# A change to a kernel

A Trainium2 kernel in raw Bass for eight cores. Each change is traced through the code before it is run; then its result is given, and at the end why.

## The inputs

From the reference program:

~~~python
D_MODEL = 1024
BATCH = 8
SEQ = 2048
DEPTH = 1
DEC_BATCH = 128
DEC_SEQ = 1
EXPAND = 2
D_MIX = EXPAND * D_MODEL
W_A = D_MIX // 2
W_B = D_MIX - W_A
CONV_WIDTH = 31
B_HEADS = 8
B_HEAD_DIM = W_B // B_HEADS
CHUNK = 128
D_IN = 3 * W_A + 3 * W_B
EPS = 1e-6
def setup_inputs(seed: int = 0) -> dict:
    key = jax.random.key(seed)
    ks = jax.random.split(key, 16)
    f32 = jnp.float32
    x_prompt = jax.random.normal(ks[0], (BATCH, SEQ, D_MODEL), f32)
    x_sample = jax.random.normal(ks[1], (DEC_BATCH, DEC_SEQ, D_MODEL), f32)
    state_conv = 0.5 * jax.random.normal(ks[2], (DEPTH, DEC_BATCH, CONV_WIDTH - 1, W_A), f32)
    norm_g = 1.0 + 0.01 * jax.random.normal(ks[3], (DEPTH, D_MODEL), f32)
    w_in = jax.random.normal(ks[4], (DEPTH, D_MODEL, D_IN), f32) * D_MODEL ** -0.5
    conv_w = jax.random.normal(ks[5], (DEPTH, CONV_WIDTH, W_A), f32) * CONV_WIDTH ** -0.5
    conv_b = 0.01 * jax.random.normal(ks[6], (DEPTH, W_A), f32)
    a_ln_g = 1.0 + 0.01 * jax.random.normal(ks[7], (DEPTH, W_A), f32)
    a_ln_b = 0.01 * jax.random.normal(ks[8], (DEPTH, W_A), f32)
    b_ln_g = 1.0 + 0.01 * jax.random.normal(ks[9], (DEPTH, W_B), f32)
    b_ln_b = 0.01 * jax.random.normal(ks[10], (DEPTH, W_B), f32)
    w_s = jax.random.normal(ks[11], (DEPTH, B_HEADS, CHUNK, CHUNK), f32) * CHUNK ** -0.5
    b_s = 1.0 + 0.01 * jax.random.normal(ks[12], (DEPTH, B_HEADS, CHUNK), f32)
    w_out = jax.random.normal(ks[13], (DEPTH, D_MIX, D_MODEL), f32) * (0.5 * D_MIX ** -0.5)
    final_g = 1.0 + 0.01 * jax.random.normal(ks[14], (D_MODEL,), f32)
    return {"x_prompt": x_prompt, "x_sample": x_sample, "state_conv": state_conv,
            "norm_g": norm_g, "w_in": w_in, "conv_w": conv_w, "conv_b": conv_b,
            "a_ln_g": a_ln_g, "a_ln_b": a_ln_b, "b_ln_g": b_ln_g, "b_ln_b": b_ln_b,
            "w_s": w_s, "b_s": b_s, "w_out": w_out, "final_g": final_g}
~~~

## The kernel

This version passes the check below. Parts that the changes do not touch are left out, as marked.

~~~python
import numpy as np
from contextlib import ExitStack
import concourse.bass as bass
import concourse.mybir as mybir
from concourse.bass_utils import run_bass_kernel_spmd
F32 = mybir.dt.float32
BF16 = mybir.dt.bfloat16
AF = mybir.ActivationFunctionType
ALU = mybir.AluOpType
AX = mybir.AxisListType
D = 1024
DIN = 6144
CW = 31
EPS = 1e-6
N_CORES = 8
SEQ = 2048
NS = 16
NTOK = SEQ + NS
PH = 16
# ... lines 20 to 22 left out
class Pairs:
    def __init__(self, tiles):
# ... lines 25 to 27 left out
        self.of = {}
    def take(self, eng, key, *release):
        i = self.n % len(self.tiles)
        self.n += 1
        for sem, value in self.held[i]:
            eng.wait_ge(sem, value)
        self.held[i] = [release[j:j + 2] for j in range(0, len(release), 2)]
        self.of[key] = self.tiles[i]
        return self.tiles[i]
V_PE = [0, 1, 2, 3, 4, 5, 6, 7, 8, 9, 16, 10, 15, 11, 12, 13, 14]
V_ORDER = [0, 1, 2, 3, 4, 5, 6, 7, 8, 9, 10, 15, 16, 11, 12, 13, 14]
O_PE = [0, 1, 2, 3, 4, 5, 6, 7, 16, 8, 9, 10, 11, 12, 13, 14, 15]
O_ORDER = [0, 1, 2, 3, 4, 5, 6, 7, 8, 9, 16, 10, 11, 12, 13, 14, 15]
# ... lines 41 to 47 stand in the diff
def bf16_of(tile):
    return tile[:].bitcast(BF16)
def tile_of(n):
    return n * 128, (128 if n < 16 else NS)
def build_program():
# ... lines 53 to 66 left out
    fgB_d = din("fgB", [128, D])
# ... lines 68 to 70 left out
    y_d = dout("y", [SEQ, D])
# ... lines 72 to 77 left out
    with es:
        base = 8320
        place = {"at": base}
        def at(name, off, shape, dt):
            return nc.alloc_sbuf_tensor_at("s_" + name, list(shape), dt, offset=off)
# ... lines 83 to 87 left out
        def new(name, shape, dt=F32):
            n = 4 if dt == F32 else 2
            for s in shape[1:]:
                n *= s
            return at(name, region(n), shape, dt)
        def sem(name):
            return es.enter_context(nc.semaphore(name))
        r_xt = base
        xT = new("xT", [128, 8, NTOK], BF16)
        r2 = region(34816)
        r3 = region(32768)
        mixA = new("mixA", [128, 8, NTOK], BF16)
        r5 = region(33024)
        ring = new("ring", [128, 4, 8, 256], BF16)
        tb = region(12288)
        rl = region(4096)
        Cm = new("Cm", [128, 8, 128])
        wsT = new("wsT", [128, 8, 128], BF16)
        aS = new("aS", [NS, D])
        ident = new("ident", [128, 128], BF16)
        ones = new("ones", [128, 128], BF16)
        vec = new("vec", [128, 56])
        M8 = new("M8", [128, 8])
        mhalf = new("mhalf", [128, 16])
        coef = new("coef", [128, 16])
        sel = new("sel", [128, 4, 16], BF16)
        vnT = new("vnT", [128, 8, NS])
        slS = new("slS", [128, 8, NS], BF16)
        yt = new("yt", [128, 2, 8, 128], BF16)
        smx = new("smx", [128, 51])
# ... lines 118 to 124 stand in the diff
        vhat = at("vhat", r2, [128, 16, D], BF16)
        wst = at("wst", r3, [128, 4, 2048], F32)
        st = at("st", r3, [120, 2, D], F32)
# ... lines 128 to 130 left out
        WO = at("WO", r3, [128, 16, D], BF16)
        T = at("T", r5, [128, 2, 8, 8, LAGS], BF16)
        Wl = at("Wl", r5 + 12288, [128, 2, NG * LAGS], BF16)
        vW2 = at("vW2", r5 + 18432, [128, 2, 8, 256], BF16)
        cbB = at("cbB", r5 + 26720, [128, D], F32)
        slf = at("slf", r5 + 24768, [128, 8, NS], F32)
        yt2 = at("yt2", r5 + 28896, [128, 2, 8, 128], BF16)
        w30B = at("w30B", r5 + 22624, [NS, D], F32)
        YS = at("YS", r5 + 26720, [NS, D], BF16)
        mixB = at("mixB", r5, [128, 8, NTOK], BF16)
        xh = at("xh", tb, [128, 4, D], BF16)
        junk = at("junk", tb + 8192, [128, D], BF16)
# ... lines 143 to 151 left out
        aS4 = at("aS4", r3 + 31744, [128, 256], F32)
        vhatS = at("vhatS", tb + 8192, [NS, D], BF16)
        tS = at("tS", rl, [NS, D], F32)
# ... lines 155 to 160 stand in the diff
        ng, alg, alb, blg, blb, ws00, bs0 = (vec[:, 8 * i:8 * i + 8] for i in range(7))
        xss, xms, xr = smx[:, 0:17], smx[:, 17:34], smx[:, 34:51]
        vbn = smv[:, 0:204].rearrange("p (t k) -> p t k", k=12)
        vmv = smv[:, 204:238].rearrange("p (t k) -> p t k", k=2)
        vr, vnb = smv[:, 238:255], smv[:, 255:272]
        lbn = sml[:, 0:192].rearrange("p (t k) -> p t k", k=12)
# ... lines 167 to 173 stand in the diff
        d_ws = sem("d_ws")
        d_bs = sem("d_bs")
        d_xf = [sem("d_xf%d" % i) for i in range(8)]
# ... lines 177 to 197 left out
        d_yo = [sem("d_yo%d" % i) for i in range(4)]
# ... lines 199 to 208 left out
        pe_yts = sem("pe_yts")
        pe_o = sem("pe_o")
        pe_oh = sem("pe_oh")
        act_ss = sem("act_ss")
        act_xt = sem("act_xt")
        act_sg = sem("act_sg")
# ... lines 215 to 218 left out
        act_gb = sem("act_gb")
        act_nrm = sem("act_nrm")
        act_ln = sem("act_ln")
# ... lines 222 to 227 stand in the diff
        dve_xt = sem("dve_xt")
        dve_wc = sem("dve_wc")
        dve_cm = sem("dve_cm")
# ... lines 231 to 244 left out
        dve_mb = sem("dve_mb")
# ... lines 246 to 251 left out
        dve_slf = sem("dve_slf")
        dve_os = sem("dve_os")
        dve_ya = sem("dve_ya")
# ... lines 255 to 260 stand in the diff
        pool_x = sem("pool_x")
        pool_cs = sem("pool_cs")
# ... lines 263 to 266 left out
        pool_y = sem("pool_y")
        block = es.enter_context(nc.Block())
        @block.tensor
        def _(pe):
            def warm(n, i=3):
                for _ in range(n):
                    pe.matmul(out=pairs.tiles[i][:, 512:1024], lhsT=ones[:], rhs=ones[:, 0:1].broadcast_to([128, 512]),
                              start=True, stop=True)
            def x_transposes(p):
                col, n, t0, nt = PARTS[p]
                if nt == 2:
                    bk = bf16_of(pairs.take(pe, ("xt", p, 0), act_xt, p + 1, dve_xt, p + 1))
                    halves = [bk[:, 0:1024], bk[:, 1024:2048]]
                else:
                    halves = [bf16_of(pairs.take(pe, ("xt", p, 0), act_xt, p + 1)),
                              bf16_of(pairs.take(pe, ("xt", p, 1), dve_xt, p + 1))]
                if p == 0:
                    pe.wait_ge(pool_c, 2)
                for i in range(nt):
                    t = t0 + i
                    pe.wait_ge(dve_xh, t + 1)
                    for k in range(8):
                        c = (k % 4) * n + i * 128
                        ins = pe.transpose(out=halves[k // 4][:, c:c + 128], in_=xh[:, t % 4, k * 128:(k + 1) * 128],
                                           identity=ident[:])
                    ins.then_inc(pe_xt, 1)
            def x_transposes_sample():
                bk = bf16_of(pairs.take(pe, "xts", act_xt, 7))
                pe.wait_ge(dve_xh, 17)
                for k in range(8):
                    ins = pe.transpose(out=bk[:, k * 16:k * 16 + NS], in_=xh[0:NS, 0, k * 128:(k + 1) * 128],
                                       identity=ident[0:NS, 0:NS])
                ins.then_inc(pe_xt, 1)
            def feature_major(bk, s, col, n):
                for j in range(2):
                    for k in range(8):
                        ins = pe.matmul(out=bk[:, j * 512:j * 512 + n], lhsT=ring[:, s, k, j * 128:(j + 1) * 128],
                                        rhs=xT[:, k, col:col + n], start=(k == 0), stop=(k == 7))
                return ins
            def gate(s, p):
                i = G_ORDER.index((s, p))
                bk = pairs.take(pe, ("g", s, p), act_sg, i + 1)
                if p == 0:
                    pe.wait_ge(dve_wc, s + 1)
                if s == 0:
                    pe.wait_ge(act_xt, p + 1)
                    if p < 6:
                        pe.wait_ge(dve_xt, p + 1)
                feature_major(bk, s, PARTS[p][0], PARTS[p][1]).then_inc(pe_g, 1)
            def row_sums():
# ... lines 317 to 319 left out
                for half in range(2):
                    ins = pe.matmul(out=bk[:, half * 512:(half + 1) * 512], lhsT=ones[:],
                                    rhs=wsT[:, 4 * half:4 * half + 4, :].rearrange("p h t -> p (h t)"),
                                    start=True, stop=True)
                ins.then_inc(pe_rs, 1)
            def conv_in(c2, u):
# ... lines 326 to 333 left out
                if u == 8:
                    for k in range(8):
                        w = ring[:, s:s + 2, k, :] if c2 else vW2[:, :, k, :]
                        for j in range(4):
                            ins = pe.matmul(out=bk[32 * j:32 * j + NS, 0:128], lhsT=xT[:, k, SEQ:NTOK],
# ... lines 339 to 341 left out
                for j in range(2):
                    for k in range(8):
                        w = ring[:, s:s + 2, k, :] if c2 else vW2[:, :, k, :]
                        ins = pe.matmul(out=bk[:, j * 512:(j + 1) * 512], lhsT=xT[:, k, 2 * u + j:SEQ:PH], rhs=w,
                                        start=(k == 0), stop=(k == 7))
                ins.then_inc(pe_a, 1)
            def conv(c2, q):
# ... lines 349 to 354 left out
                for g in range(8):
                    for d in range(3):
                        ins = pe.matmul(out=bk[:, g * 128:(g + 1) * 128],
# ... lines 358 to 361 left out
            def v_tile(n):
                t = V_PE[n]
                if t == 16:
                    bk = pairs.take(pe, ("v", t), act_raw, 1)
                    for k in range(8):
                        for j in range(4):
                            w = ring[:, 2 + j, k, :] if j < 2 else vW2[:, j - 2, k, :]
                            ins = pe.matmul(out=bk[32 * j:32 * j + NS, 0:256], lhsT=xT[:, k, SEQ:NTOK], rhs=w,
# ... lines 370 to 378 left out
                for half in range(2):
                    for k in range(8):
                        w = ring[:, 2:4, k, :] if half == 0 else vW2[:, :, k, :]
                        ins = pe.matmul(out=bk[0:P, half * 512:(half + 1) * 512], lhsT=xT[:, k, col:col + P], rhs=w,
                                        start=(k == 0), stop=(k == 7))
                ins.then_inc(pe_v, 1)
            def v_transposes_sample():
                bk = bf16_of(pairs.take(pe, "vt", dve_vt, 1))
                pe.wait_ge(act_vh, V_ORDER.index(16) + 1)
                for h in range(8):
                    ins = pe.transpose(out=bk[:, h * 16:h * 16 + NS], in_=vhatS[0:NS, h * 128:(h + 1) * 128],
                                       identity=ident[0:NS, 0:NS])
                ins.then_inc(pe_vt, 1)
# ... lines 392 to 398 left out
            def spatial(h, j):
# ... lines 400 to 402 left out
                for i in range(8):
                    ins = pe.matmul(out=bk[:, i * 128:(i + 1) * 128], lhsT=vhat[:, 8 * j + i, h * 128:(h + 1) * 128],
                                    rhs=wsT[:, h, :], start=True, stop=True, skip_group_check=True)
                ins.then_inc(pe_gt, 1)
            def sample_conv():
# ... lines 408 to 410 left out
                for half in range(2):
                    for g in range(4):
                        ins = pe.matmul(out=bk[0:NS, half * 512:(half + 1) * 512], lhsT=sel[0:120, g, :],
                                        rhs=prod[:, g, half * 512:(half + 1) * 512], start=(g == 0), stop=(g == 3))
                ins.then_inc(pe_sc, 1)
            def y_transposes_sample():
                bk = bf16_of(pairs.take(pe, "yts", dve_slf, 1))
                pe.wait_ge(dve_sl, 5)
                for c in range(8):
                    ins = pe.transpose(out=bk[:, c * 16:c * 16 + NS], in_=YS[0:NS, c * 128:(c + 1) * 128],
                                       identity=ident[0:NS, 0:NS])
                ins.then_inc(pe_yts, 1)
            def out_proj(n):
                t = O_PE[n]
                if t == 16:
                    bk = pairs.take(pe, ("o", t), dve_os, 1)
                    for k in range(16):
                        m = mixA if k < 8 else mixB
                        for j in range(4):
                            ins = pe.matmul(out=bk[32 * j:32 * j + NS, 0:256], lhsT=m[:, k % 8, SEQ:NTOK],
                                            rhs=WO[:, k, 256 * j:256 * j + 256], start=(k == 0), stop=(k == 15))
                    ins.then_inc(pe_o, 1)
                    return
                col, P = tile_of(t)
                bk = pairs.take(pe, ("o", t), dve_ya, O_ORDER.index(t) + 1)
# ... lines 436 to 439 left out
                for half in range(2):
                    for k in range(16):
                        if n == 0 and half == 0 and k % 2 == 0:
                            pe.wait_ge(d_wo[k // 2], 16)
                        if half == 0 and k == 8:
                            pe.wait_ge(dve_mb, 36 + t // 4)
# ... lines 446 to 454 stand in the diff
            warm(8)
            gate(0, 0)
            warm(10)
            x_transposes(1)
# ... lines 459 to 480 stand in the diff
            x_transposes(5)
            gate(2, 4)
# ... lines 483 to 503 left out
            for h in range(8):
                for b in range(4):
# ... lines 506 to 520 stand in the diff
                P = tile_of(t)[1]
                act.wait_ge(d_xf[t % 8], 16 * (t // 8 + 1))
                if t:
                    act.wait_ge(act_ss, t)
                act.activation(out=junk[0:P, :], in_=xf[0:P, t % 8, :], func=AF.Square,
                               accum_out=xss[0:P, t:t + 1]).then_inc(act_ss, 1)
            def x_out(p):
                col, n, t0, nt = PARTS[p]
                act.wait_ge(pe_xt, t0 + nt)
                if p == 0:
                    act.wait_ge(d_vec, 16)
                bk = bf16_of(pairs.of["xt", p, 0])
                for k in range(4):
                    ins = act.activation(out=xT[:, k, col:col + n], in_=bk[:, k * n:(k + 1) * n], func=AF.Copy,
                                         scale=ng[:, k:k + 1])
                ins.then_inc(act_xt, 1)
            def x_out_sample():
                act.wait_ge(pe_xt, 17)
                bk = bf16_of(pairs.of["xts"])
                for k in range(8):
                    ins = act.activation(out=xT[:, k, SEQ:NTOK], in_=bk[:, k * 16:k * 16 + NS], func=AF.Copy,
                                         scale=ng[:, k:k + 1])
                ins.then_inc(act_xt, 1)
            def gate(s, p):
                col, n = PARTS[p][0:2]
                act.wait_ge(pe_g, G_ORDER.index((s, p)) + 1)
                act.activation(out=mixA[:, 2 * s:2 * s + 2, col:col + n],
                               in_=pairs.of["g", s, p][:].rearrange("p (a b) -> p a b", a=2)[:, :, 0:n],
                               func=AF.Silu).then_inc(act_sg, 1)
            def tanh(c2, u):
# ... lines 551 to 555 left out
                if u < 8:
                    act.activation(out=th[:, n % 2, :, :], in_=bk[:].rearrange("p (a b) -> p a b", a=2)[:, :, 0:256],
                                   func=AF.Tanh, scale=0.5).then_inc(act_th, 1)
                else:
                    act.activation(out=th[:, n % 2, 0, 0:64], in_=bk[:, 0:64], func=AF.Tanh, scale=0.5).then_inc(act_th, 1)
            def last_rows(j):
                act.wait_ge(d_csp, 32 * (6 + j))
                act.activation(out=rowsf[96:128, :, :].rearrange("q p (g c) -> q g p c", c=8),
                               in_=X[96:128, 1, 16 * j:16 * j + 16, :].rearrange("q g (p c) -> q g p c", c=8),
                               func=AF.Copy, scale=0.5).then_inc(act_cs, 1)
            def v_raw(n):
                act.wait_ge(dve_bn, 2 * n + 2)
                act.activation(out=vraw[:], in_=pairs.of["v", 15][:], func=AF.Copy).then_inc(act_raw, 1)
            def v_raw_sample():
# ... lines 570 to 572 left out
                act.activation(out=vS4[:], in_=pairs.of["v", 16][:, 0:256], func=AF.Copy).then_inc(act_raw, 1)
            def v_norm(n):
                t = V_ORDER[n]
                P = tile_of(t)[1]
# ... lines 577 to 590 left out
                act.activation(out=out, in_=pairs.of["v", t][:] if t < 16 else vrawS[:], func=AF.Identity, scale=vr[0:P, t:t + 1],
                               bias=vnb[0:P, t:t + 1]).then_inc(act_vh, 1)
            def head_gate(h, b):
# ... lines 594 to 600 left out
                act.activation(out=sgb[:, n % 2, 0:cols], in_=pairs.of["b", h, b][:, 0:cols],
                               func=AF.Silu).then_inc(act_gb, 1)
            def conv_norm(f):
                if f == 8:
                    act.wait_ge(dve_ln, 2)
                act.activation(out=Y[:, :, f, :], in_=Y[:, :, f, :], func=AF.Identity, scale=lr[:, f:f + 1],
                               bias=lnb[:, f:f + 1]).then_inc(act_nrm, 1)
            def ln_silu(i):
# ... lines 609 to 614 left out
                act.activation(out=sl[:, i % 2, :].rearrange("p (b f) -> p b f", f=8),
                               in_=turned[i % 2][c].rearrange("p f b -> p b f"), func=AF.Silu, scale=alg[:, c:c + 1],
                               bias=alb[:, c:c + 1]).then_inc(act_ln, 1)
            def ln_silu_sample():
                act.wait_ge(dve_slf, 2)
                act.activation(out=slS[:], in_=slf[:], func=AF.Silu).then_inc(act_lns, 1)
            def y_square_last():
# ... lines 622 to 631 stand in the diff
                if n:
                    act.wait_ge(act_ys, n)
                act.activation(out=yjunk[0:P, :], in_=yb[0:P, n % 4, :], func=AF.Square,
                               accum_out=yss[0:P, n:n + 1]).then_inc(act_ys, 1)
            act.dma_start(out=vec[:], in_=vec_d).then_inc(d_vec, 16)
            act.wait_ge(pool_c, 3)
            act.activation(out=yss[:, 0:1], in_=mhalf[:, 0:1], func=AF.Silu)
            mean_square(0)
            mean_square(1)
            x_out(0)
            mean_square(2)
# ... lines 643 to 675 stand in the diff
            gate(0, 4)
            mean_square(16)
            gate(1, 4)
            x_out(5)
# ... lines 680 to 699 left out
            for h in range(8):
                for b in range(4):
# ... lines 702 to 705 left out
                    if h == 1 and b == 0:
                        conv_norm(14)
                        conv_norm(15)
# ... lines 709 to 715 stand in the diff
                    conv_norm(12)
                    conv_norm(13)
# ... lines 718 to 725 stand in the diff
                P = tile_of(t)[1]
                dve.wait_ge(act_ss, t + 1)
                dve.tensor_scalar(out=xms[0:P, t:t + 1], in0=xss[0:P, t:t + 1], scalar1=1.0 / D, scalar2=EPS,
                                  op0=ALU.mult, op1=ALU.add).then_inc(dve_ms, 1)
            def x_apply(t):
                P = tile_of(t)[1]
# ... lines 732 to 734 left out
                dve.tensor_scalar(out=xh[0:P, t % 4, :], in0=xf[0:P, t % 8, :], scalar1=xr[0:P, t:t + 1], scalar2=None,
                                  op0=ALU.mult).then_inc(dve_xh, 1)
            def weight_cast(s):
                dve.wait_ge(d_wst[s], 16)
                dve.tensor_copy(out=ring[:, s, :, :].rearrange("p k j -> p (k j)"),
                                in_=wst[:, s, :]).then_inc(dve_wc, 1)
            def x_out(p):
                col, n, t0, nt = PARTS[p]
                dve.wait_ge(pe_xt, t0 + nt)
                if p == 0:
                    dve.wait_ge(d_vec, 16)
                bk = bf16_of(pairs.of["xt", p, 0])[:, 1024:2048] if nt == 2 else bf16_of(pairs.of["xt", p, 1])
                for k in range(4):
                    ins = dve.tensor_scalar(out=xT[:, 4 + k, col:col + n], in0=bk[:, k * n:(k + 1) * n],
                                            scalar1=ng[:, 4 + k:5 + k], scalar2=None, op0=ALU.mult)
                ins.then_inc(dve_xt, 1)
            def conv_in(c2, u):
# ... lines 752 to 761 left out
                if u == 8:
                    dve.scalar_tensor_tensor(out=aS4[:, 64 * c2:64 * (c2 + 1)], in0=th[:, n % 2, 0, 0:64], scalar=1.0,
                                             in1=bk[:, 64:128], op0=ALU.add, op1=ALU.mult).then_inc(dve_x, 1)
                    return
                for j in range(2):
                    p = 2 * u + j
                    dve.scalar_tensor_tensor(out=X[:, c2 % 2, :, p * 8:(p + 1) * 8],
                                             in0=th[:, n % 2, j, :].rearrange("p (g c) -> p g c", c=8), scalar=1.0,
                                             in1=bk[:, j * 512 + 256:(j + 1) * 512].rearrange("p (g c) -> p g c", c=8),
                                             op0=ALU.add, op1=ALU.mult).then_inc(dve_x, 1)
            def conv_matrix(i):
# ... lines 773 to 778 left out
                for c in range(8):
                    ins = dve.tensor_scalar(out=T[:, i % 2, :, c, :],
                                            in0=Wl[:, c2 % 2, q * n:(q + 1) * n].rearrange("p (g l) -> p g l", l=LAGS),
                                            scalar1=M8[:, c:c + 1], scalar2=None, op0=ALU.mult)
                ins.then_inc(dve_t, 1)
            def conv_out(i):
# ... lines 785 to 794 left out
                dve.tensor_tensor(out=Y[:, c // 128, :, j:j + 64].rearrange("p f (g c) -> p g f c", c=8),
                                  in0=pairs.of["cv", i][:].rearrange("p (g c f) -> p g f c", f=PH, c=8),
                                  in1=cbB[:, c:c + 64].rearrange("p (g c) -> p g c", c=8).unsqueeze(2)
                                  .broadcast_to([128, 8, PH, 8]), op=ALU.add).then_inc(dve_y, 1)
            def v_stats(n):
                t = V_ORDER[n]
                P = tile_of(t)[1]
# ... lines 802 to 829 left out
            def conv_norm_scale():
# ... lines 831 to 834 left out
                dve.tensor_scalar(out=lmv[:, :, 1], in0=lmv[:, :, 1], scalar1=EPS, scalar2=None,
                                  op0=ALU.add).then_inc(dve_ln, 1)
            def conv_norm_shift():
                dve.wait_ge(pool_l, 1)
                dve.scalar_tensor_tensor(out=lnb[:], in0=lmv[:, :, 0], scalar=-1.0, in1=lr[:], op0=ALU.mult,
                                         op1=ALU.mult).then_inc(dve_ln, 1)
                dve.wait_ge(dve_ln, 2)
            def conv_norm(f):
                dve.tensor_scalar(out=Y[:, :, f, :], in0=Y[:, :, f, :], scalar1=lr[:, f:f + 1], scalar2=lnb[:, f:f + 1],
                                  op0=ALU.mult, op1=ALU.add).then_inc(dve_nrm, 1)
            def head_u(h, b):
                n = h * 5 + b
                dve.wait_ge(act_gb, n + 1)
                if n >= 2:
                    dve.wait_ge(dve_mb, n - 1)
# ... lines 850 to 852 left out
                dve.tensor_tensor(out=ug[:, n % 2, 0:cols], in0=pairs.of["b", h, b][:, 512:512 + cols],
                                  in1=sgb[:, n % 2, 0:cols], op=ALU.mult).then_inc(dve_ug, 1)
            def spatial(h, b):
# ... lines 856 to 860 left out
                if i >= 2:
                    dve.wait_ge(dve_mb, (i - 2) // 4 * 5 + (i - 2) % 4 + 1)
                gk = pairs.of["gt", h, b // 2]
                dve.scalar_tensor_tensor(
# ... lines 865 to 867 left out
                    op0=ALU.mult, op1=ALU.add).then_inc(dve_tm, 1)
            def head_mix(h, b):
                n, i = h * 5 + b, h * 4 + b
                dve.wait_ge(dve_ug, n + 1)
                if b < 4:
                    dve.wait_ge(dve_tm, i + 1)
                    dve.tensor_tensor(out=mixB[:, h, 512 * b:512 * (b + 1)], in0=tm[:, i % 2, :], in1=ug[:, n % 2, :],
                                      op=ALU.mult).then_inc(dve_mb, 1)
                else:
                    if h == 0:
                        dve.wait_ge(dve_vt, 2)
                    dve.tensor_tensor(out=mixB[:, h, SEQ:NTOK], in0=vnT[:, h, :], in1=ug[:, n % 2, 0:NS],
                                      op=ALU.mult).then_inc(dve_mb, 1)
            def sample_products(g):
# ... lines 882 to 884 left out
                dve.tensor_tensor(out=prod[:, g, :], in0=st[:, g % 2, :], in1=cw30[:], op=ALU.mult).then_inc(dve_pr, 1)
            def sample_taps():
# ... lines 887 to 889 left out
                dve.tensor_tensor(out=tS[:], in0=pairs.of["sc"][0:NS, :], in1=cbB[0:NS, :], op=ALU.add).then_inc(dve_sc, 1)
            def sample_last_tap():
                dve.wait_ge(d_w30, 16)
                dve.wait_ge(d_as, 64)
                dve.tensor_tensor(out=w30B[:], in0=w30B[:], in1=aS[:], op=ALU.mult).then_inc(dve_lt, 1)
                dve.wait_ge(dve_lt, 1)
                dve.tensor_tensor(out=w30B[:], in0=w30B[:], in1=tS[:], op=ALU.add).then_inc(dve_lt, 1)
            def sample_norm_scale():
                dve.wait_ge(dve_lt, 2)
                for half in range(2):
                    dve.bn_stats(out=sms[0:NS, 6 * half:6 * half + 6],
                                 in_=w30B[:, half * 512:(half + 1) * 512]).then_inc(dve_sl, 1)
# ... lines 902 to 904 left out
                dve.tensor_scalar(out=sms[0:NS, 13:14], in0=sms[0:NS, 13:14], scalar1=EPS, scalar2=None,
                                  op0=ALU.add).then_inc(dve_sl, 1)
            def sample_norm():
# ... lines 908 to 913 stand in the diff
                    i = 2 * c + half
                    dve.wait_ge(act_ln, i + 1)
                    dve.tensor_tensor(out=m[:, :, 8 * half:8 * half + 8],
                                      in0=sl[:, half, :].rearrange("p (b f) -> p b f", f=8),
                                      in1=m[:, :, 8 * half:8 * half + 8], op=ALU.mult).then_inc(dve_ma, 1)
            def y_add(n):
                P = tile_of(O_ORDER[n])[1]
                t = O_ORDER[n]
                if t < 16:
                    dve.wait_ge(pe_o, O_PE.index(t) + 1)
# ... lines 924 to 926 left out
                dve.tensor_tensor(out=yb[0:P, n % 4, :], in0=pairs.of["o", t][:] if t < 16 else oS[:],
                                  in1=yb[0:P, n % 4, :], op=ALU.add).then_inc(dve_ya, 1)
            def y_sample_out():
                dve.wait_ge(pe_o, O_PE.index(16) + 1)
                dve.tensor_copy(out=oS4[:], in_=pairs.of["o", 16][:, 0:256]).then_inc(dve_os, 1)
            def y_last():
                bk = pairs.of["o", 15]
                dve.wait_ge(pe_oh, 1)
# ... lines 935 to 954 stand in the diff
                dve.tensor_scalar(out=yms[0:P, n:n + 1], in0=yss[0:P, n:n + 1], scalar1=1.0 / D, scalar2=EPS,
                                  op0=ALU.mult, op1=ALU.add).then_inc(dve_ym, 1)
            def y_apply(n):
                P = tile_of(O_ORDER[n])[1]
                dve.wait_ge(pool_y, n + 1)
                if n == 0:
                    dve.wait_ge(d_fg, 16)
                dve.scalar_tensor_tensor(out=yb[0:P, n % 4, :], in0=yb[0:P, n % 4, :], scalar=yr[0:P, n:n + 1],
                                         in1=fgB[0:P, :], op0=ALU.mult, op1=ALU.mult).then_inc(dve_yf, 1)
            for t in range(2):
                x_scale(t)
                x_apply(t)
            weight_cast(0)
            x_out(0)
            for t in (2, 3):
                x_scale(t)
# ... lines 971 to 982 stand in the diff
            x_out(3)
            dve.wait_ge(pool_c, 2)
            dve.tensor_reduce(out=M8[:], in_=ident[:].rearrange("p (j c) -> p c j", c=8), axis=AX.X,
                              op=ALU.add).then_inc(dve_c, 1)
            dve.wait_ge(dve_c, 1)
            dve.tensor_scalar(out=M8[:], in0=M8[:], scalar1=0.5, scalar2=None, op0=ALU.mult).then_inc(dve_c, 1)
            dve.tensor_tensor(out=coef[:, 0:8], in0=ws00, in1=blg, op=ALU.mult).then_inc(dve_c, 1)
            dve.tensor_tensor(out=coef[:, 8:16], in0=ws00, in1=blb, op=ALU.mult).then_inc(dve_c, 1)
# ... lines 991 to 998 stand in the diff
            x_apply(16)
            for g in range(4):
# ... lines 1001 to 1005 left out
            for h in range(8):
                dve.scalar_tensor_tensor(out=Cm[:, h, :], in0=pairs.of["rs"][:, h * 128:(h + 1) * 128],
                                         scalar=blb[:, h:h + 1], in1=Cm[:, h, :], op0=ALU.mult,
                                         op1=ALU.add).then_inc(dve_cm, 1)
# ... lines 1010 to 1021 left out
            dve.tensor_scalar(out=aS4[:], in0=aS4[:], scalar1=0.5, scalar2=None, op0=ALU.mult).then_inc(dve_as, 1)
# ... lines 1023 to 1033 left out
            for h in range(8):
                for b in range(4):
# ... lines 1036 to 1053 left out
                        conv_norm(7)
                        sample_last_tap()
                    if h == 2 and b == 1:
# ... lines 1057 to 1075 stand in the diff
            for n in range(16):
                if O_ORDER[n] == 8:
                    y_sample_out()
# ... lines 1079 to 1083 left out
        def _(pool):
# ... lines 1085 to 1097 left out
            def last_rows(c2, j):
# ... lines 1099 to 1106 left out
                pool.tensor_scalar(out=rowsf[96:128, :, :].rearrange("q p (g c) -> q g p c", c=8),
                                   in0=X[96:128, c2 % 2, 16 * j:16 * j + 16, :].rearrange("q g (p c) -> q g p c", c=8),
                                   scalar1=0.5, scalar2=None, op0=ALU.mult).then_inc(pool_cs, 1)
# ... lines 1110 to 1128 left out
            for t in range(17):
                P = tile_of(t)[1]
# ... lines 1131 to 1141 left out
            pool.wait_ge(pe_g, G_ORDER.index((1, 6)) + 1)
            load_slot(6, 0)
            load_slot(7, 1)
            pool.wait_ge(pe_g, G_ORDER.index((3, 6)) + 1)
# ... lines 1146 to 1164 left out
            for n in range(17):
                t = V_ORDER[n]
                P = tile_of(t)[1]
# ... lines 1168 to 1191 left out
            for n in range(17):
                P = tile_of(O_ORDER[n])[1]
# ... lines 1194 to 1196 left out
        def _(sp):
            def load_x(t):
                P = tile_of(t)[1]
# ... lines 1200 to 1203 left out
            def load_gate(s):
                sp.dma_start(out=wst[:, s, :], in_=win_d[s]).then_inc(d_wst[s], 16)
# ... lines 1206 to 1237 left out
            def load_y(n):
                t = O_ORDER[n]
                col, P = tile_of(t)
                if n >= 4:
                    sp.wait_ge(d_yo[n % 4], 16 * (n // 4))
                sp.dma_start(out=yb[0:P, n % 4, :], in_=x_d[col:col + P, :] if t < 16 else xs_d).then_inc(d_yb[n % 4], 16)
            def store_y(n):
                t = O_ORDER[n]
                col, P = tile_of(t)
                sp.wait_ge(dve_yf, n + 1)
                sp.dma_start(out=y_d[col:col + P, :] if t < 16 else ys_d, in_=yb[0:P, n % 4, :]).then_inc(d_yo[n % 4], 16)
            load_x(0)
            load_x(1)
            load_gate(0)
# ... lines 1252 to 1260 stand in the diff
            for t in range(8, 17):
                load_x(t)
            sp.dma_start(out=wsf[:].rearrange("p h t -> p (h t)"), in_=wsT_d).then_inc(d_ws, 16)
# ... lines 1264 to 1301 left out
            sp.dma_start(out=fgB[:], in_=fgB_d).then_inc(d_fg, 16)
            for n in range(16):
# ... lines 1304 to 1306 left out
                        sp.dma_start(out=oS[:, 256 * j:256 * j + 256], in_=oS4[32 * j:32 * j + NS, :]).then_inc(d_os, 16)
                store_y(n)
# ... lines 1309 to 1315 stand in the diff
            sp.wait_ge(d_css, 16)
            sp.wait_ge(d_shift, 16)
# ... lines 1318 to 1320 left out
def _host_layout(inp):
# ... lines 1322 to 1324 left out
    def rows(v, n):
        return np.ascontiguousarray(np.broadcast_to(np.asarray(v, f).reshape(1, 1024), (n, 1024)))
# ... lines 1327 to 1342 left out
    vec = np.concatenate([pc(inp[k][0]) for k in ("norm_g", "a_ln_g", "a_ln_b", "b_ln_g", "b_ln_b")]
                         + [np.broadcast_to(ws[:, 0, 0].reshape(1, 8), (128, 8)),
                            np.broadcast_to(bs[:, 0].reshape(1, 8), (128, 8))], 1)
# ... lines 1346 to 1384 left out
~~~

## The check

Each version is built for the chip and then run in the instruction-level simulator with its race detector on. The run must end, and the outputs must be finite and agree with the reference within bounds. A version can fail by a data race, a semaphore race, a deadlock, NaN or inf, wrong values, a read of memory that it has not written, or a refusal by the build. The simulator fills memory that was never written with NaN and refuses most reads of bytes that still belong to an earlier tile.

## Change 1, to the kernel above

~~~diff
--- before.py
+++ after.py
@@ -41,7 +41,7 @@
 CHUNKS = {(1, 3): 0, (2, 2): 1, (3, 0): 2, (3, 3): 3, (4, 2): 4, (5, 0): 5, (5, 3): 6, (6, 2): 7}
 PARTS = [(0, 256, 0, 2), (256, 256, 2, 2), (512, 256, 4, 2), (768, 256, 6, 2), (1024, 512, 8, 4), (1536, 512, 12, 4),
          (SEQ, NS, 16, 1)]
-G_ORDER = [(0, 0), (1, 0), (0, 1), (1, 1), (2, 0), (2, 1), (3, 0), (3, 1), (0, 2), (1, 2), (2, 2), (3, 2), (0, 3), (1, 3),
+G_ORDER = [(0, 0), (1, 0), (0, 1), (1, 1), (2, 0), (0, 2), (1, 2), (2, 1), (2, 2), (3, 0), (3, 1), (3, 2), (0, 3), (1, 3),
            (2, 3), (3, 3), (0, 4), (1, 4), (2, 4), (3, 4), (0, 5), (1, 5), (0, 6), (1, 6), (2, 5), (3, 5), (2, 6), (3, 6)]
 def x_count(c2, u):
     return c2 * 17 + min(2 * u + 2, 17)
@@ -118,7 +118,7 @@
         smv = new("smv", [128, 17 * 12 + 17 * 2 + 34])
         sml = new("sml", [128, 16 * 12 + 16 * 2 + 32])
         sms = new("sms", [128, 16])
-        smy = new("smy", [128, 53])
+        smy = new("smy", [128, 54])
         xf = at("xf", r2, [128, 8, D], F32)
         X = at("X", r2, [128, 2, NG, 128], BF16)
         XT = at("XT", r2 + 16384, [128, 2, NG, NBK + 16], BF16)
@@ -155,6 +155,7 @@
         sl = at("sl", rl, [128, 2, D], BF16)
         yb = at("yb", r_xt, [128, 4, D], F32)
         fgB = at("fgB", r_xt + 16384, [128, D], F32)
+        ylz = at("ylz", r_xt + 27648, [128, D], F32)
         yjunk = at("yjunk", r_xt + 20480, [128, D], BF16)
         oS4 = at("oS4", r_xt + 22528, [128, 256], F32)
         oS = at("oS", r_xt + 23552, [NS, D], F32)
@@ -167,7 +168,7 @@
         lmv = sml[:, 192:224].rearrange("p (t k) -> p t k", k=2)
         lr, lnb = sml[:, 224:240], sml[:, 240:256]
         yss, yms, yr = smy[:, 0:17], smy[:, 17:34], smy[:, 34:51]
-        ylast, yhalf = smy[:, 51:52], smy[:, 52:53]
+        ylast, yhalf = smy[:, 51:53], smy[:, 53:54]
         turned = [[yt[:, j], yt2[:, j]] + [Y[:, c, 8 * j:8 * j + 8, :] for c in range(6)] for j in range(2)]
         pairs = Pairs([es.enter_context(nc.psum_tensor("pp%d" % i, [128, 1024], F32)) for i in range(4)])
         d_vec = sem("d_vec")
@@ -222,6 +223,7 @@
         act_lns = sem("act_lns")
         act_ys = sem("act_ys")
         act_yh = sem("act_yh")
+        act_yf = sem("act_yf")
         dve_c = sem("dve_c")
         dve_ms = sem("dve_ms")
         dve_xh = sem("dve_xh")
@@ -255,6 +257,7 @@
         dve_yh = sem("dve_yh")
         dve_ym = sem("dve_ym")
         dve_yf = sem("dve_yf")
+        dve_yz = sem("dve_yz")
         pool_c = sem("pool_c")
         pool_ws = sem("pool_ws")
         pool_z = sem("pool_z")
@@ -446,9 +449,16 @@
                         m = mixA if k < 8 else mixB
                         ins = pe.matmul(out=bk[0:P, half * 512:(half + 1) * 512], lhsT=m[:, k % 8, col:col + P],
                                         rhs=WO[:, k, half * 512:(half + 1) * 512], start=(k == 0), stop=(k == 15))
-                    if n == 16 and half == 0:
-                        ins.then_inc(pe_oh, 1)
                 ins.then_inc(pe_o, 1)
+            def out_proj_last():
+                bk = pairs.take(pe, ("o", 15), dve_ya, 17)
+                pe.wait_ge(dve_mb, 39)
+                for c, n in ((0, 512), (512, 256), (768, 256)):
+                    for k in range(16):
+                        m = mixA if k < 8 else mixB
+                        ins = pe.matmul(out=bk[:, c:c + n], lhsT=m[:, k % 8, 1920:2048], rhs=WO[:, k, c:c + n],
+                                        start=(k == 0), stop=(k == 15))
+                    ins.then_inc(pe_oh if c < 768 else pe_o, 1)
             pe.wait_ge(pool_c, 3)
             warm(28)
             x_transposes(0)
@@ -459,22 +469,22 @@
             gate(1, 0)
             gate(0, 1)
             gate(1, 1)
+            x_transposes(2)
+            pe.wait_ge(act_sg, 2)
+            warm(3)
             gate(2, 0)
-            gate(2, 1)
-            pe.wait_ge(act_sg, 5)
-            warm(4, 2)
-            x_transposes(2)
-            warm(3, 2)
-            gate(3, 0)
-            gate(3, 1)
             gate(0, 2)
             gate(1, 2)
+            gate(2, 1)
+            gate(2, 2)
+            gate(3, 0)
             x_transposes(3)
-            gate(2, 2)
+            gate(3, 1)
             gate(3, 2)
-            for s in range(3):
-                gate(s, 3)
+            gate(0, 3)
+            gate(1, 3)
             x_transposes(4)
+            gate(2, 3)
             gate(3, 3)
             gate(0, 4)
             gate(1, 4)
@@ -506,15 +516,16 @@
                     if b % 2 == 0 and h:
                         spatial(h, b // 2)
                     head_in(h, b)
+                    if b == 0 and h == 5:
+                        y_transposes_sample()
                     if b == 0 and h == 0:
                         spatial(0, 0)
                     if b == 2 and h == 0:
                         spatial(0, 1)
                 head_in(h, 4)
-                if h == 4:
-                    y_transposes_sample()
-            for n in range(17):
+            for n in range(16):
                 out_proj(n)
+            out_proj_last()
         @block.scalar
         def _(act):
             def mean_square(t):
@@ -622,10 +633,17 @@
                 act.wait_ge(dve_yh, 1)
                 act.wait_ge(act_ys, 16)
                 act.activation(out=yjunk[:, 0:512], in_=yb[:, 0, 0:512], func=AF.Square,
-                               accum_out=ylast[:]).then_inc(act_yh, 1)
+                               accum_out=ylast[:, 0:1]).then_inc(act_yh, 1)
+                act.wait_ge(dve_yh, 3)
+                act.activation(out=yjunk[:, 512:768], in_=yb[:, 0, 512:768], func=AF.Square,
+                               accum_out=ylast[:, 1:2]).then_inc(act_yh, 1)
                 act.wait_ge(dve_ya, 17)
-                act.activation(out=yjunk[:, 512:1024], in_=yb[:, 0, 512:1024], func=AF.Square,
+                act.activation(out=yjunk[:, 768:1024], in_=yb[:, 0, 768:1024], func=AF.Square,
                                accum_out=yss[:, 16:17]).then_inc(act_ys, 1)
+            def y_apply_last():
+                act.wait_ge(dve_yz, 1)
+                act.wait_ge(pool_y, 17)
+                act.activation(out=ylz[:, 512:1024], in_=ylz[:, 512:1024], func=AF.Copy, scale=yr[:, 16:17]).then_inc(act_yf, 1)
             def y_square(n):
                 P = tile_of(O_ORDER[n])[1]
                 act.wait_ge(dve_ya, n + 1)
@@ -643,33 +661,33 @@
             mean_square(3)
             gate(0, 0)
             x_out(1)
+            mean_square(4)
+            mean_square(5)
             gate(1, 0)
             gate(0, 1)
-            mean_square(4)
             gate(1, 1)
-            mean_square(5)
+            x_out(2)
             gate(2, 0)
+            gate(0, 2)
+            mean_square(6)
+            gate(1, 2)
+            mean_square(7)
             gate(2, 1)
-            x_out(2)
-            mean_square(6)
+            mean_square(8)
+            gate(2, 2)
+            mean_square(9)
             gate(3, 0)
-            mean_square(7)
+            mean_square(10)
+            x_out(3)
             gate(3, 1)
-            gate(0, 2)
-            mean_square(8)
-            gate(1, 2)
-            x_out(3)
-            mean_square(9)
-            gate(2, 2)
-            mean_square(10)
+            mean_square(11)
             gate(3, 2)
-            mean_square(11)
+            mean_square(12)
             gate(0, 3)
-            mean_square(12)
+            mean_square(13)
             gate(1, 3)
-            mean_square(13)
+            x_out(4)
             gate(2, 3)
-            x_out(4)
             mean_square(14)
             gate(3, 3)
             mean_square(15)
@@ -709,7 +727,7 @@
                     if (h, b) in CHUNKS:
                         ln_silu(2 * CHUNKS[h, b])
                         ln_silu(2 * CHUNKS[h, b] + 1)
-                    if h == 5 and b == 2:
+                    if h == 6 and b == 0:
                         ln_silu_sample()
                 head_gate(h, 4)
                 if h == 0:
@@ -718,8 +736,9 @@
             for n in range(16):
                 y_square(n)
             y_square_last()
-            act.wait_ge(dve_yf, 18)
-            act.dma_start(out=y_d[1920:2048, 512:1024], in_=yb[:, 0, 512:1024]).then_inc(d_yo[0], 16)
+            y_apply_last()
+            act.wait_ge(act_yf, 1)
+            act.dma_start(out=y_d[1920:2048, 512:1024], in_=ylz[:, 512:1024]).then_inc(d_yo[0], 16)
         @block.vector
         def _(dve):
             def x_scale(t):
@@ -908,6 +927,14 @@
                 dve.wait_ge(pool_s, 1)
                 dve.tensor_scalar(out=YS[:], in0=w30B[:], scalar1=sms[0:NS, 12:13], scalar2=sms[0:NS, 14:15],
                                   op0=ALU.subtract, op1=ALU.mult).then_inc(dve_sl, 1)
+            def sample_affine():
+                dve.wait_ge(pe_yts, 1)
+                bk = bf16_of(pairs.of["yts"])
+                dve.tensor_tensor(out=slf[:], in0=bk[:, 0:128].rearrange("p (c s) -> p c s", s=NS),
+                                  in1=alg.unsqueeze(2).broadcast_to([128, 8, NS]), op=ALU.mult).then_inc(dve_slf, 1)
+                dve.wait_ge(dve_slf, 1)
+                dve.tensor_tensor(out=slf[:], in0=slf[:], in1=alb.unsqueeze(2).broadcast_to([128, 8, NS]),
+                                  op=ALU.add).then_inc(dve_slf, 1)
             def mix_a(c):
                 m = mixA[:, c, 0:SEQ].rearrange("p (b f) -> p b f", f=PH)
                 for half in range(2):
@@ -935,20 +962,33 @@
                 dve.wait_ge(d_yb[0], 80)
                 dve.tensor_tensor(out=yb[:, 0, 0:512], in0=bk[:, 0:512], in1=yb[:, 0, 0:512],
                                   op=ALU.add).then_inc(dve_yh, 1)
+                dve.wait_ge(dve_yh, 1)
+                dve.tensor_tensor(out=ylz[:, 0:512], in0=yb[:, 0, 0:512], in1=fgB[:, 0:512], op=ALU.mult)
                 dve.wait_ge(act_yh, 1)
-                dve.tensor_scalar(out=yhalf[:], in0=ylast[:], scalar1=1.0 / D, scalar2=EPS, op0=ALU.mult,
+                dve.tensor_scalar(out=yhalf, in0=ylast[:, 0:1], scalar1=1.0 / D, scalar2=EPS, op0=ALU.mult,
                                   op1=ALU.add).then_inc(dve_yh, 1)
+                dve.wait_ge(pe_oh, 2)
+                dve.tensor_tensor(out=yb[:, 0, 512:768], in0=bk[:, 512:768], in1=yb[:, 0, 512:768],
+                                  op=ALU.add).then_inc(dve_yh, 1)
+                dve.wait_ge(dve_yh, 3)
+                dve.tensor_tensor(out=ylz[:, 512:768], in0=yb[:, 0, 512:768], in1=fgB[:, 512:768], op=ALU.mult)
                 dve.wait_ge(pe_o, 17)
-                dve.tensor_tensor(out=yb[:, 0, 512:1024], in0=bk[:, 512:1024], in1=yb[:, 0, 512:1024],
+                dve.tensor_tensor(out=yb[:, 0, 768:1024], in0=bk[:, 768:1024], in1=yb[:, 0, 768:1024],
                                   op=ALU.add).then_inc(dve_ya, 1)
+                dve.wait_ge(act_yh, 2)
+                dve.scalar_tensor_tensor(out=yhalf, in0=ylast[:, 1:2], scalar=1.0 / D, in1=yhalf, op0=ALU.mult,
+                                         op1=ALU.add).then_inc(dve_yh, 1)
+                dve.wait_ge(dve_ya, 17)
+                dve.tensor_tensor(out=ylz[:, 768:1024], in0=yb[:, 0, 768:1024], in1=fgB[:, 768:1024],
+                                  op=ALU.mult).then_inc(dve_yz, 1)
                 dve.wait_ge(act_ys, 17)
-                dve.wait_ge(dve_yh, 2)
-                dve.scalar_tensor_tensor(out=yms[:, 16:17], in0=yss[:, 16:17], scalar=1.0 / D, in1=yhalf[:], op0=ALU.mult,
+                dve.wait_ge(dve_yh, 4)
+                dve.scalar_tensor_tensor(out=yms[:, 16:17], in0=yss[:, 16:17], scalar=1.0 / D, in1=yhalf, op0=ALU.mult,
                                          op1=ALU.add).then_inc(dve_ym, 1)
                 dve.wait_ge(pool_y, 17)
-                for c in (0, 512):
-                    dve.scalar_tensor_tensor(out=yb[:, 0, c:c + 512], in0=yb[:, 0, c:c + 512], scalar=yr[:, 16:17],
-                                             in1=fgB[:, c:c + 512], op0=ALU.mult, op1=ALU.mult).then_inc(dve_yf, 1)
+                dve.wait_ge(dve_yz, 1)
+                dve.tensor_scalar(out=ylz[:, 0:512], in0=ylz[:, 0:512], scalar1=yr[:, 16:17], scalar2=None,
+                                  op0=ALU.mult).then_inc(dve_yf, 1)
             def y_scale(n):
                 P = tile_of(O_ORDER[n])[1]
                 dve.wait_ge(act_ys, n + 1)
@@ -971,12 +1011,12 @@
                 x_apply(t)
             weight_cast(1)
             x_out(1)
-            weight_cast(2)
             for t in (4, 5):
                 x_scale(t)
                 x_apply(t)
+            weight_cast(2)
+            x_out(2)
             weight_cast(3)
-            x_out(2)
             for t in (6, 7):
                 x_scale(t)
                 x_apply(t)
@@ -991,8 +1031,11 @@
             dve.wait_ge(dve_c, 4)
             dve.tensor_tensor(out=coef[:, 8:16], in0=coef[:, 8:16], in1=bs0, op=ALU.add).then_inc(dve_c, 1)
             for p in (4, 5):
-                for t in range(4 * p - 8, 4 * p - 4):
-                    x_scale(t)
+                t0 = 4 * p - 8
+                x_scale(t0)
+                for t in range(t0, t0 + 4):
+                    if t < t0 + 3:
+                        x_scale(t + 1)
                     x_apply(t)
                 x_out(p)
             x_scale(16)
@@ -1057,19 +1100,13 @@
                         sample_norm_scale()
                     if h == 3 and b == 1:
                         sample_norm()
+                    if h == 5 and b == 1:
+                        sample_affine()
                     if (h, b) in CHUNKS:
                         mix_a(CHUNKS[h, b])
                 head_u(h, 4)
                 head_mix(h, 4)
-                if h == 4:
-                    dve.wait_ge(pe_yts, 1)
-                    bk = bf16_of(pairs.of["yts"])
-                    dve.tensor_tensor(out=slf[:], in0=bk[:, 0:128].rearrange("p (c s) -> p c s", s=NS),
-                                      in1=alg.unsqueeze(2).broadcast_to([128, 8, NS]), op=ALU.mult).then_inc(dve_slf, 1)
-                    dve.wait_ge(dve_slf, 1)
-                    dve.tensor_tensor(out=slf[:], in0=slf[:], in1=alb.unsqueeze(2).broadcast_to([128, 8, NS]),
-                                      op=ALU.add).then_inc(dve_slf, 1)
-                if h == 5:
+                if h == 6:
                     dve.wait_ge(act_lns, 1)
                     dve.tensor_tensor(out=mixA[:, :, SEQ:NTOK], in0=slS[:], in1=mixA[:, :, SEQ:NTOK],
                                       op=ALU.mult).then_inc(dve_mas, 1)
@@ -1252,9 +1289,9 @@
             load_x(2)
             load_x(3)
             load_gate(1)
-            load_gate(2)
             load_x(4)
             load_x(5)
+            load_gate(2)
             load_gate(3)
             load_x(6)
             load_x(7)
@@ -1309,7 +1346,7 @@
                 if n + 3 < 17:
                     load_y(n + 3)
             sp.wait_ge(dve_yf, 17)
-            sp.dma_start(out=y_d[1920:2048, 0:512], in_=yb[:, 0, 0:512]).then_inc(d_yo[0], 16)
+            sp.dma_start(out=y_d[1920:2048, 0:512], in_=ylz[:, 0:512]).then_inc(d_yo[0], 16)
             for i in range(4):
                 sp.wait_ge(d_yo[i], 96 if i == 0 else 64)
             sp.wait_ge(d_csp, 256)
~~~

### Trace

1. The hunks in order.
 - `G_ORDER` is reordered; it indexes `pe_g`/`act_sg` counts.
 - `smy` grows to 54, and `ylast` becomes two columns.
 - `ylz` is new at `r_xt + 27648`, 4096 bytes.
 - Semaphores `act_yf` and `dve_yz` are new.
 - PE: `out_proj_last` writes columns 0:512, 512:768 and 768:1024, with increments on `pe_oh`, `pe_oh` and `pe_o`.
 - PE: the gate/transpose/warm order changes, and `y_transposes_sample` moves to h=5, b=0.
 - ACT: the last square is split in three, `y_apply_last` is new, the front order changes, and `ln_silu_sample` moves from (5,2) to (6,0).
 - DVE: `sample_affine` runs at (5,1), `y_last` is rewritten, the cast/scale order changes, and the `act_lns` wait moves from the end of h=5 to the end of h=6.
 - SP: load order changes, and the last store reads `ylz`.

2. Does the gate order agree across engines? PE issues 00, 10, 01, 11, 20, 02, 12, 21, 22, 30, 31, 32, 03, 13, 23, 33. ACT issues the same list, and so does the new `G_ORDER`. The counts therefore match on both sides.

3. Does `warm(3)` overwrite a live tile? The takes are xt0→0, g00→1, xt1→2, g10→3, g01→0, g11→1, xt2→2. The warm matmuls write tile 3, columns 512:1024, last held by (1,0) at index 1, which is released at `act_sg` 2. The line `pe.wait_ge(act_sg, 2)` stands directly before them, and the next take, g20, gets tile 3. Closed.

4. Can the new front order deadlock? `gate(2, 0)` needs `dve_wc` 3; `weight_cast(2)` comes before `x_out(2)` on DVE. `x_out(2)` needs `pe_xt` 6; `x_transposes(2)` needs `dve_xh` 5 and 6, given earlier by t=4,5, which need ACT's squares 4 and 5, now ahead of `gate(1, 0)`. `gate(3, 0)` needs cast 4, which follows `x_out(2)`. `x_transposes(3)` needs `dve_xh` 8, hence squares 6 and 7, after ACT's gates (0,2) and (1,2), both earlier on PE. In the loop for p=4 the scales run 8, 9, then apply 8, scale 10, apply 9, scale 11, apply 10, apply 11; none is missed. No cycle shows; the waits inside `x_apply` and `load_x` are left out in part.

5. Does `ylz` overlap a neighbour? `fgB` covers 16384..20480, `yjunk` ..22528, `oS4` ..23552, `oS` 23552..27648, and `ylz` 27648..31744, inside xT's 33024 bytes. xT's last readers precede the final output matmuls. Each `ylz` column is written before it is scaled: 0:512, 512:768 and 768:1024 by DVE, then `dve_yz` 1 guards the ACT read of 512:1024. Closed.

6. Are the tail counts met? `dve_yf` gives 16 from `y_apply` plus 1, and SP waits 17. `dve_yh` increments run: add half (1), `yhalf` (2), add quarter (3), accumulate (4). ACT's waits at 1 and 3 fit. `d_yo[0]` gets 4 ring stores plus 2, which is 96. These agree.

7. Are PE and DVE kept out of one PSUM bank in the tail? A pair tile is `[128, 1024]` F32, two banks: columns 0:512 and 512:1024. In `out_proj_last` the group `(512, 256)` ends with `ins.then_inc(pe_oh if c < 768 else pe_o, 1)`, raising `pe_oh` to 2. PE then issues sixteen matmuls into `bk[:, 768:1024]` with no wait between. DVE does `dve.wait_ge(pe_oh, 2)` and reads `in0=bk[:, 512:768]`. That read and those writes are in the same 2 KiB bank, on all four quadrants. The Trainium skill's page "PSUM — Partial Sum Buffer" states that a TensorE write and a VectorE access to one bank and quadrant at once raise `PSUM_COLLISION`, even at disjoint columns, and that hardware does not arbitrate.

8. Could something delay the read past the writes? DVE's earlier wait is `act_yh` 1, which hangs on the first half only. The wait `pe_o` 17, which covers the third group, comes after the read of 512:768. Nothing holds PE at c=768 either: its take and `dve_mb` waits are at the head. The former code read 512:1024 only after `pe_o` 17, so its concurrent read was in the other bank. The conflict is unordered from both sides.

9. Is the moved sample path ordered with mixB? mixB is `[128, 8, NTOK]` bf16 at r5, 4128 bytes per head; head 6 starts at 24768, exactly where `slf` stands (512 bytes, columns 0:256 of head 6). Formerly DVE waited `act_lns` 1 at the end of h=5, before any head 6 write. Now that wait comes at the end of h=6. ACT reads `slf` in `ln_silu_sample` at (6,0), while DVE's `head_mix(6, 0)` writes `mixB[:, 6, 0:512]`.

10. Does another wait close step 9? `head_mix` waits only `dve_ug` and `dve_tm`. `head_u(6, 0)` waits `act_gb` 31, raised by `head_gate(6, 0)`. That call lies in ACT's left-out lines 702 to 705 or nowhere in the loop, so it precedes `ln_silu_sample`. The increment thus says nothing of the `slf` read. The order of DVE's calls in lines 1036 to 1053 is left out; a plain head_u, spatial, head_mix order leaves the write-after-read open.

11. Does `yts` block its tile? After it come head_in(5,1), spatial(5,1), head_in(5,2), and head_in(5,3) on the same tile, waiting `dve_slf` 1. DVE's `sample_affine` is at (5,1), needing head_in(5,1) only. `dve_sl` 5 arrives at h=3, and YS is read before head 6 writes, since DVE waited `pe_yts`. Closed.

12. Weighing: the bank conflict of step 7 rests wholly on printed lines. The `slf` overwrite of step 9 would be met earlier in the run, with some left-out lines. Both are unordered accesses to the same memory, and no hang, refusal or unwritten read precedes them. The forecast is a data race.

Verdict before the run: it fails with a data race (chance of passing: 3 in 100).

### Result

The version failed with a data race.

~~~text
RaceCondition: Single-core race (core 0)
WRITE(s_mixB_82) without proper synchronization with prior op READ(s_slf_78) which is Activation instruction #190, but this WRITE is only synchronized with Activation instructions through #189.
Prior Instruction I-4195 : ACT Activation out=[dt.bfloat16@s_slS_57_set:[[128, 128], [1, 128]]] in=[dt.float32@s_slf_78_set:[[128, 128], [1, 128]], 0, 1, 0] func=ActivationFunctionType.Silu  update:S[act_lns]++1
Current Instruction I-5245 : DVE TensorTensor out=[dt.bfloat16@s_mixB_82_set+12384:[[16512, 128], [1, 512]]] in=[dt.float32@s_tm_92_set:[[1024, 128], [1, 512]], dt.float32@s_ug_91_set:[[1024, 128], [1, 512]]] op=AluOpType.mult  update:S[dve_mb]++1
~~~

## Trying a fix

Step 9 found it: s_mixB_82+12384 is 6·2064, head 6 column 0; READ(s_slf_78) is ACT #190, update act_lns, and the write knows ACT only through #189. ACT's (5,2) and DVE's end-of-h=5 wait return. Step 7's shared bank is mended with a second pair tile.

~~~diff
--- before.py
+++ after.py
@@ -455,4 +455,6 @@
                 pe.wait_ge(dve_mb, 39)
                 for c, n in ((0, 512), (512, 256), (768, 256)):
+                    if c == 768:
+                        bk = pairs.take(pe, "ol", dve_ya, 17)
                     for k in range(16):
                         m = mixA if k < 8 else mixB
@@ -728,5 +730,5 @@
                         ln_silu(2 * CHUNKS[h, b])
                         ln_silu(2 * CHUNKS[h, b] + 1)
-                    if h == 6 and b == 0:
+                    if h == 5 and b == 2:
                         ln_silu_sample()
                 head_gate(h, 4)
@@ -974,5 +976,5 @@
                 dve.tensor_tensor(out=ylz[:, 512:768], in0=yb[:, 0, 512:768], in1=fgB[:, 512:768], op=ALU.mult)
                 dve.wait_ge(pe_o, 17)
-                dve.tensor_tensor(out=yb[:, 0, 768:1024], in0=bk[:, 768:1024], in1=yb[:, 0, 768:1024],
+                dve.tensor_tensor(out=yb[:, 0, 768:1024], in0=pairs.of["ol"][:, 768:1024], in1=yb[:, 0, 768:1024],
                                   op=ALU.add).then_inc(dve_ya, 1)
                 dve.wait_ge(act_yh, 2)
@@ -1107,5 +1109,5 @@
                 head_u(h, 4)
                 head_mix(h, 4)
-                if h == 6:
+                if h == 5:
                     dve.wait_ge(act_lns, 1)
                     dve.tensor_tensor(out=mixA[:, :, SEQ:NTOK], in0=slS[:], in1=mixA[:, :, SEQ:NTOK],
~~~

The wait for act_lns 1 now precedes every head 6 write, and ACT at (5,2) needs only sample_affine of (5,1), so no cycle is likely. The extra take reuses the tile of output tile 12, released at dve_ya 14, which DVE reaches without the last tile. The rewritten tail's counts agree on paper, but the failed run may have stopped before testing them, and left-out loop lines remain a risk. Chance of passing: 85 in 100.

The patched version passed the check.

The pass bears out the `act_lns` order, though the patched version was not run on a chip. The patch cures the overwrite. It gives up the later Silu and later `mixA` sample multiply, while the transposes at (5,0) and `sample_affine` at (5,1) stay. Moving only DVE's wait might have kept ACT's move. The `"ol"` tile separates step 7's banks, but no run tested that hunk alone, so no run shows its need; that rests on the rule quoted in step 7.

## Why change 1 failed

The deciding rule is write-after-read over shared bytes: the write of `mixB[:, 6, 0:512]`, whose first 256 columns lie over `slf`, has to be ordered after the Silu that reads `slf`, whatever name the bytes carry. It comes from the placement of both tensors in r5. Before the change, DVE's wait for `act_lns` closed h=5, ahead of any head 6 write. The change moved that wait to the end of h=6, after those writes, and moved the Silu to (6,0). The Trainium skill's page "Trainium Architecture — The Big Picture" calls unsynced concurrent access to the same memory a real hazard, so a chip could read overwritten `slf` too.

The trace in hindsight. The forecast was right. Step 9 named the reported pair; step 12 leaned on the bank conflict of step 7 but said that `slf` would be met earlier. False words in step 8: "which hangs on the first half only"; `y_square_last` also has `act.wait_ge(act_ys, 16)` before that increment, which does not hold PE back. Step 10 rested on left-out lines, and the message settles that the write was not ordered after the read. Step 11 leaned on left-out lines as well. Step 7's conflict was never reported: the message names another pair. The patched version does not have it: the third group goes to the tile taken as `"ol"`, and DVE reads `pairs.of["ol"][:, 768:1024]`.

To carry over. When a change moves a read and its completion wait later, list every later write to the bytes of that buffer, under any name laid over it, and check that each is still ordered after the read, by that wait or by another.
